# A change to a kernel

A Trainium2 kernel in raw Bass. Each change is traced through the code before it is run; then its result is given, and at the end why.

## The inputs

From the reference program:

~~~python
D_MODEL = 1024
BATCH = 1
SEQ = 256
DEPTH = 2
GRID_W = 64
NA_HEADS = 8
NA_HEAD_DIM = 64
NA_WIDTH = NA_HEADS * NA_HEAD_DIM
NA_WIN_ROWS = 8
NA_WIN_COLS = 16
NA_COL_BLOCK = NA_WIN_COLS
NA_KEY_COL_BLOCK = 2 * NA_WIN_COLS
DIFF_HEADS = 4
DIFF_HEAD_DIM = 64
DIFF_QK_WIDTH = DIFF_HEADS * 2 * DIFF_HEAD_DIM
DIFF_V_WIDTH = DIFF_HEADS * 2 * DIFF_HEAD_DIM
MLA_HEADS = 8
MLA_NOPE_DIM = 64
MLA_ROPE_DIM = 32
MLA_V_DIM = 64
MLA_Q_RANK = 384
MLA_KV_RANK = 256
MLA_WIDTH = MLA_HEADS * MLA_V_DIM
N_BRANCH = 3
BRANCH_WIDTH = 512
D_IN = 3 * NA_WIDTH + 2 * DIFF_QK_WIDTH + DIFF_V_WIDTH + MLA_Q_RANK + MLA_KV_RANK + MLA_ROPE_DIM + N_BRANCH * D_MODEL
D_FF = -(-8 * D_MODEL // (3 * 256)) * 256
ROPE_THETA = 500000.0
DIFF_ROT_DIM = DIFF_HEAD_DIM // 4
Q_BLOCK = 128
DN_ALPHA = (2 * DEPTH) ** 0.25
DN_BETA = (8 * DEPTH) ** -0.25
LN_EPS = 1e-5
RMS_EPS = 1e-6
CHUNK = 128
N_HEADS = 8
N_KV_HEADS = 2
HEAD_DIM = 64
GQA_GROUP = N_HEADS // N_KV_HEADS
SG_HEADS = 8
CONV_W = 3
def setup_inputs(seed=0):
    out = dict(first_inputs(seed))
    for name, value in second_inputs(seed + 1).items():
        if name != "x":
            out[name + "_2"] = value
    return out
def setup_inputs(seed=0):
    import zlib
    import numpy as np
    out = dict(_drawn_inputs(seed))
    spreads = {}
    factors = {'b_gate': 8.0,
     'na_rpb': 8.0,
     'diff_subln_g': 8.0,
     'mla_q_norm_g': 8.0,
     'mla_kv_norm_g': 8.0,
     'w_mla_qb': 3.157,
     'k_norm_g_2': 2.686,
     'sg_norm_g_2': 3.865,
     'conv_b_2': 3.826}
    for name, (base, spread) in spreads.items():
        noise = np.random.default_rng([zlib.crc32(name.encode()), seed]).standard_normal(out[name].shape)
        drawn = base * np.exp(spread * noise) if base else spread * noise
        out[name] = __import__('jax').numpy.asarray(drawn.astype(out[name].dtype))
    for name, factor in factors.items():
        out[name] = (out[name] * factor).astype(out[name].dtype)
    return out
~~~

## The kernel

This version passes the check below. Parts that the changes do not touch are left out, as marked.

~~~python
from contextlib import ExitStack
from collections import defaultdict, namedtuple
from itertools import chain
import math
import concourse.bass as bass
from concourse import mybir
F32 = mybir.dt.float32
F32R = mybir.dt.float32r
BF16 = mybir.dt.bfloat16
ALU = mybir.AluOpType
ACT = mybir.ActivationFunctionType
AX = mybir.AxisListType
P = 128
S = 256
D = 1024
DEPTH = 2
RING = 3
SPLIT = 4
PIECE = 2048
FF = 2816
FC = 256
NSTEP = FF // FC
# ... lines 23 to 31 left out
SBUF = (
    ("raw", [P, RING, PIECE], F32), ("whi", [P, SPLIT, PIECE], F32R), ("wlo", [P, SPLIT, PIECE], F32R),
    ("x", [P, 2, D], F32), ("xT", [P, 8, 2, S], F32R),
    ("aTh", [P, 4, S], F32R), ("aTl", [P, 4, S], F32R), ("bTh", [P, 5, S], F32R), ("bTl", [P, 5, S], F32R),
    ("proj", [P, 2, PROJ], F32), ("gate", [P, 2, 2 * D], F32), ("vec", [P, 2 * D], F32),
    ("rpb", [P, 8, 2, S], F32), ("qk", [P, 2, 2 * S], F32), ("prob", [P, 4, 2, S], F32),
# ... lines 38 to 42 left out
SEMS = (
    "raw0", "raw1", "raw2",
    "w_hi", "w_lo", "w_used",
    "th0_sum",
    "free0", "free1", "free2",
    "x_in", "x_in2", "par", "vec", "lay", "gate_b", "gate_b2", "ln_in", "stored",
# ... lines 49 to 59 left out
    "up_in", "up_low", "up_read", "up_silu", "up_out", "hidden", "h_turned", "h_hi", "h_lo", "x_sum",
    "tables", "vv_squared", "sg_in", "sg_mixed", "o_turned", "o_hi", "o_lo", "conv_w", "conv_up", "conv_in", "conv_sum", "conv_silu", "conv_out", "conv_low", "conv_read", "conv_root",
)
Sems = namedtuple("Sems", SEMS)
Tensors = namedtuple("Tensors", [n for n, _, _ in SBUF] + ["ps", "down", "cw", "sgw", "brow", "xTh", "xTl"])
Kernel = namedtuple("Kernel", "nc t out m s raws free size first after call bank halves seen")
class Count(defaultdict):
    def __init__(self):
        super().__init__(int)
# ... lines 69 to 79 stand in the diff
        seq += [((1, L, "n", j), (PIECE, PIECE)) for j in range(3)]
        seq += [((1, L, "d", j), (PIECE, PIECE)) for j in range(2)]
        seq += [((1, L, "lq"), (4 * MLA_Q,) * 2), ((1, L, "lkv"), (4 * (MLA_KV + MLA_R),) * 2)]
        seq += [((1, L, "d", 2), (PIECE, PIECE))]
        seq += [((1, L, "g", 0, j), (PIECE, PIECE)) for j in range(2)]
        seq += [((1, L, "q", j), (3 * 384,)) for j in range(2)]
        seq += [((1, L, "kv", j), (2 * 512,)) for j in range(2)]
        seq += [((1, L, "b", 0, j), (PIECE,)) for j in range(2)]
        seq += [((1, L, "g", 1, j), (PIECE, PIECE)) for j in range(2)]
        seq += [((1, L, "b", 1, j), (PIECE,)) for j in range(2)]
# ... lines 90 to 100 stand in the diff
def build(nc, t, out):
    first, after, call, size = {}, {}, {}, []
    for name, pieces in gemm_names():
        first[name], after[name], call[name] = len(size), len(size) + len(pieces), len(call) + 1
        size += pieces
    with ExitStack() as ctx:
        sb = [ctx.enter_context(nc.sbuf_tensor(name, shape, dt)) for name, shape, dt in SBUF]
        ps = ctx.enter_context(nc.psum_tensor("ps", [P, 8, 512], F32))
# ... lines 109 to 114 left out
        k = Kernel(nc, t, out, m, s, (s.raw0, s.raw1, s.raw2), (s.free0, s.free1, s.free2), size, first, after, call,
# ... lines 116 to 121 left out
def sync_program(k):
    SP, t, m, s = k.nc.sync, k.t, k.m, k.s
    n = Count()
    def load_piece(src, kts, width, src2=None):
# ... lines 126 to 130 left out
        elif kts > 1:
# ... lines 132 to 141 left out
    def load_ffn(b, w_in, w_out, L):
        wi = w_in[L].rearrange("(k p) n -> p k n", p=P)
        wo = w_out[L].rearrange("(k p) n -> p k n", p=P)
        def load_up(c):
            for kt in (0, 4):
                load_piece(wi[:, kt:kt + 4, c * FC:(c + 1) * FC], 4, 2 * FC,
                           wi[:, kt:kt + 4, c * FC + FF:(c + 1) * FC + FF])
        def load_down(c):
            load_piece(wo[:, 2 * c:2 * c + 2, :], 2, D)
        for c in range(b):
            load_up(c)
        for c in range(b, NSTEP):
            load_up(c)
            load_down(c - b)
        for c in range(NSTEP - b, NSTEP):
            load_down(c)
    def load_block(w, kts, c0, width):
        load_piece(w.rearrange("(k p) n -> p k n", p=P)[:, kts[0]:kts[1], c0:c0 + width], kts[1] - kts[0], width)
    def load_parameters(L):
        for dst, src in ((m.pcol[:], t["pcol2"][L]), (m.sgw, t["sgw"][L]),
                         (m.brow, t["brow2"][L:L + 1, :].broadcast_to([P, 640]))):
            SP.dma_start(dst, src).then_inc(s.par, 16)
    def out_of_psum(name):
        for th in range(2):
# ... lines 166 to 168 left out
    for dst, src in ((m.ident[:], t["ident"]), (m.rope[:], t["rope"].rearrange("(h p) c -> p h c", p=P))):
        SP.dma_start(dst, src).then_inc(s.par, 16)
    for L in range(DEPTH):
# ... lines 172 to 203 left out
        for j in range(2):
            for kt in (0, 4):
                load_block(t["w_out"][L], (kt, kt + 4), j * 512, 512)
        for j in range(2):
            out_of_psum((1, L, "g", 2, j))
        SP.dma_start(m.vec[:, 0:D], t["ln1_g"][L:L + 1, :].broadcast_to([P, D])).then_inc(s.ln_in, 16)
        SP.dma_start(m.vec[:, D:2 * D], t["ln1_b"][L:L + 1, :].broadcast_to([P, D])).then_inc(s.ln_in, 16)
# ... lines 211 to 217 stand in the diff
    for L in range(DEPTH):
        w2 = t["w_in_2"][L].rearrange("(k p) n -> p k n", p=P)
        for c0 in (0, 512, VV2, U2):
            if c0 == 512:
                load_piece(w2[:, :, c0:c0 + 256], 8, 256)
            else:
                for kt in (0, 4):
# ... lines 225 to 228 left out
        load_ffn(2, t["w_up_2"], t["w_down_2"], L)
# ... lines 230 to 232 left out
    for th in range(2):
# ... lines 234 to 236 left out
def pool_program(k):
    PO, t, m, s = k.nc.gpsimd, k.t, k.m, k.s
    n = Count()
    def rsqrt(sem, dst, hv, mul, eps, out=None):
        PO.wait_ge(sem, n.up(sem.name))
        PO.tensor_scalar(dst, dst, mul, eps, ALU.mult, ALU.add).then_inc(s.pool_step, 1)
        PO.wait_ge(s.pool_step, n.up("step"))
        PO.tensor_tensor(dst, dst, hv, ALU.pow).then_inc(out or s.rstd, 1)
    def rsqrt_moment(th):
        PO.wait_ge(s.moments, n.up("moments"))
        dst = m.small[:, th:th + 1]
        PO.tensor_scalar(dst, m.mv[:, th, 1:2], 1.0, LN_EPS, ALU.mult, ALU.add).then_inc(s.pool_step, 1)
# ... lines 249 to 253 left out
    for th in range(2):
# ... lines 255 to 257 left out
    def rope_tables(L):
        PO.wait_ge(s.par, 32 + 48 * (L + 1))
        if L:
            PO.wait_ge(s.rotated, 2 * DEPTH + 2 * L)
        else:
            PO.dma_start(m.cw, t["conv"][0]).then_inc(s.conv_w, 16)
# ... lines 264 to 273 left out
    for L in range(DEPTH):
# ... lines 275 to 293 left out
    for L in range(DEPTH):
# ... lines 295 to 303 left out
        for th in range(2):
            rsqrt(s.x_sq, *rows(28 + th, 1), 1.0 / D, RMS_EPS, out=s.x_root)
        if L + 1 < DEPTH:
            PO.wait_ge(s.conv_sum, 2 * NSTEP * (L + 1))
            PO.dma_start(m.cw, t["conv"][L + 1]).then_inc(s.conv_w, 16)
def tensor_program(k):
    PE, m, s = k.nc.tensor, k.m, k.s
    ps = m.ps
    n = Count()
    def gemm(name, kts, outs, width, stat, first=True, last=True, toff=0, ths=(0, 1), parts=None, before=None):
        i0 = k.first[name]
        views = []
        for i, c in enumerate(kts):
            w = c * width * len(outs(0))
            views.append([x[:, (i0 + i) % SPLIT, 0:w].rearrange("p (k n w) -> p k n w", k=c, w=width)
                          for x in (m.whi, m.wlo)])
        for th in ths:
            kt = 0
            for i, c in enumerate(kts):
                if parts is not None and i not in parts:
                    kt += c
                    continue
                hi, lo = views[i]
                if th == 0:
                    PE.wait_ge(s.w_lo, i0 + i + 1)
                for j in range(c):
                    if before:
                        before(th, kt)
                    ah = stat[0][:, toff + kt, th * P:(th + 1) * P]
                    al = stat[1][:, toff + kt, th * P:(th + 1) * P]
                    for b, o in enumerate(outs(th)):
                        PE.matmul(o, ah, hi[:, j, b], start=first and kt == 0, stop=False)
                    for b, o in enumerate(outs(th)):
                        PE.matmul(o, ah, lo[:, j, b], start=False, stop=False)
                    for b, o in enumerate(outs(th)):
                        mm = PE.matmul(o, al, hi[:, j, b], start=False, stop=last and j == c - 1 and i == len(kts) - 1)
                    kt += 1
                    if th == 0 and i == len(kts) - 1 and j == c - 1:
                        mm.then_inc(s.th0_sum, 1)
                    if th == 1 and j == c - 1:
                        mm.then_inc(s.w_used, 1)
                        n.up("pieces")
    def by_features(name, before, first, joined=True):
        i0 = k.first[name]
        for pair in range(2):
            for kt in range(8):
                slot, j, end = (i0 + kt // 4) % SPLIT, kt % 4, kt == 7
                before(pair, kt)
                if pair == 0 and j == 0:
                    PE.wait_ge(s.w_lo, i0 + kt // 4 + 1)
                for f in (2 * pair, 2 * pair + 1):
                    o, b = j * 2 * FC + f * P, f ^ first
                    hi, lo = [x[:, slot, o:o + P] for x in (m.whi, m.wlo)]
                    if not joined:
                        PE.matmul(ps[:, b, 0:S], hi, m.xTh[:, kt], start=kt == 0, stop=False)
                        PE.matmul(ps[:, b, 0:S], lo, m.xTh[:, kt], start=False, stop=False)
                        mm = PE.matmul(ps[:, b, 0:S], hi, m.xTl[:, kt], start=False, stop=end)
                        continue
                    if not end:
                        PE.matmul(ps[:, b, :], hi, m.xT[:, kt], start=kt == 0, stop=False)
                    mm = PE.matmul(ps[:, b, 0:S], lo, m.xTh[:, kt], start=False, stop=False)
                    if end:
                        mm = PE.matmul(ps[:, b, :], hi, m.xT[:, kt], start=False, stop=True)
                if pair == 0 and end:
                    mm.then_inc(s.th0_sum, 1)
                if pair == 1 and j == 3:
                    mm.then_inc(s.w_used, 1)
                    n.up("pieces")
    def wide(banks, width):
        return lambda th: [ps[:, banks[th], 0:width]]
    def narrow(th):
        return [ps[:, 4 + 2 * th + b, :] for b in range(2)]
    xT, aT, bT = (m.xTh, m.xTl), (m.aTh, m.aTl), (m.bTh, m.bTl)
# ... lines 377 to 381 left out
        bank = ps[:, 4 + 2 * th + n4, :].rearrange("p (k s) -> p k s", k=4)
        for kt in range(4):
# ... lines 384 to 386 left out
    def turn_x(th, n4, ready=None):
        if ready:
            bank, nth = k.bank[ready, th]
            PE.wait_ge(k.free[bank], nth)
        else:
            PE.wait_ge(s.normed, n.up("normed"))
        x_lo[th, n4] = turn_quarter(x_cols, th, n4)
    def x_ready(th, kt):
        if kt in (0, 4):
# ... lines 396 to 404 left out
    def half(name, th, kts, width, stat, toff=0, before=None):
        i0, b = k.first[name], next_bank(name, th)
        o, kt = ps[:, b, 0:width], 0
        for i, count in enumerate(kts):
            hi, lo = [x[:, (i0 + i) % SPLIT, 0:count * width].rearrange("p (k w) -> p k w", k=count)
# ... lines 410 to 412 left out
            for j in range(count):
# ... lines 414 to 416 left out
                end = j == count - 1 and i == len(kts) - 1
# ... lines 418 to 423 left out
                if th == 1 and j == count - 1:
                    mm.then_inc(s.w_used, 1)
# ... lines 426 to 429 left out
    def chunk(name, kts, width, stat, toff=0, before=None):
# ... lines 431 to 434 left out
        for th in range(2):
# ... lines 436 to 458 left out
        for th in range(2):
# ... lines 460 to 470 left out
        for kt in range(2):
# ... lines 472 to 478 left out
        for kt in range(2):
# ... lines 480 to 485 left out
    def end_in_bank_2(left):
        last = n["halves"]
# ... lines 488 to 492 left out
    def bank_free(b):
        PE.wait_ge(k.free[b], used[b])
# ... lines 495 to 499 left out
        k.bank[name, th] = (b, used[b])
        return b
    PE.wait_ge(s.par, 32)
# ... lines 503 to 506 left out
    for L in range(DEPTH):
        def cols(*name):
            return chunk((1, L, *name), (4, 4), 512, xT)
        def branch(i, j, stat, before=None):
# ... lines 511 to 520 left out
        for i, (j, th, before) in enumerate(((0, 0, x_ready), (1, 0, x_ready_turn), (0, 1, x_ready), (1, 1, None))):
# ... lines 522 to 570 left out
        def pairs_ready(m0):
            def ready(th, kt):
# ... lines 573 to 658 left out
        ready = pairs_ready(m0)
        def half_done(th, kt):
            ready(th, kt)
            if (th, kt) == (1, 0):
                mark((1, L, "w", "first"))
        for width in branch(2, 0, aT, half_done):
# ... lines 665 to 675 left out
        for width in branch(2, 1, aT, half_way):
# ... lines 677 to 686 left out
            if (th, kt) == (1, 0):
                PE.wait_ge(s.turn_lo, turned[3])
        def w_turn(th, kt):
            if kt == 2:
                for n4 in range(2):
                    turn_x(0, n4)
        for i, (j, th, before) in enumerate(((0, 0, merged_ready), (1, 0, None), (0, 1, merged_ready), (1, 1, w_turn))):
# ... lines 694 to 712 stand in the diff
            if (th, kt) == (0, 7):
                turn_x(1, 0)
            if (th, kt) == (1, 0):
                turn_x(1, 1)
# ... lines 717 to 762 stand in the diff
            if kt in ((1, 2), (5, 6))[L == 0]:
                turn_x(1, kt - (1, 5)[L == 0])
        for i, (name, kts, width, th, before) in enumerate((("q", (4, 4), 512, 0, x_ready), ("k", (8,), 256, 0, x_ready_turn),
                                                            ("q", (4, 4), 512, 1, x_ready), ("k", (8,), 256, 1, None))):
            for kt, _ in enumerate(half((2, L, name), th, kts, width, xT, before=before)):
                if (i, kt) == (2, 4):
                    mark((2, L, "q", "half"))
# ... lines 770 to 782 left out
        for th in range(2):
# ... lines 784 to 809 left out
        fill = filler((2, L, "at"), chain(chunk((2, L, "u"), (4, 4), 512, xT), sg_mix(0), sg_mix(1), sg_turn(0), sg_turn(1),
                                          *[chunk((2, L, "s", j), (4,), 512, bT, before=sg_ready) for j in range(2)]), 1000)
# ... lines 812 to 817 left out
        def turn_weights(i):
# ... lines 819 to 821 left out
            for kt in range(2):
                for th in range(2):
                    mm = PE.transpose(ps[:, 5, kt * S + th * P:kt * S + (th + 1) * P],
                                      m.prob[:, i % 4, th, kt * P:(kt + 1) * P], m.ident[:])
# ... lines 826 to 874 left out
        for i, (j, th, before) in enumerate(((0, 0, outputs_ready), (1, 0, None), (0, 1, out_turn), (1, 1, None))):
# ... lines 876 to 893 left out
        def up(c, before=None):
            gemm((2, L, "up", c), (4, 4), wide((0, 1), 2 * FC), 2 * FC, xT, before=before)
        def up_features(c):
            def ready(pair, kt):
# ... lines 898 to 901 left out
                elif kt == 0:
                    PE.wait_ge(s.conv_read, 2 * (NSTEP - 2) * L + 2 * (c - 2) + pair + 1)
# ... lines 904 to 906 left out
        def down(c, th, before=None):
            if not th:
                PE.wait_ge(s.h_lo, n.up("h_lo"))
            gemm((2, L, "dn", c), (2,), narrow, 512, aT, first=c == 0, last=c == NSTEP - 1, toff=c % 2 * 2, ths=(th,),
                 before=before)
# ... lines 912 to 922 left out
        up(0, before=up_turn)
# ... lines 924 to 931 left out
def scalar_program(k):
    AC, t, m, s = k.nc.scalar, k.t, k.m, k.s
    ps = m.ps
    n = Count()
    def split_to(pieces):
        while n["split"] < min(pieces, len(k.size)):
            i = n.up("split") - 1
            slot, w = i % RING, k.size[i]
            AC.wait_ge(k.raws[slot], 32 * (i // RING + 1))
            if i >= SPLIT:
                AC.wait_ge(s.w_used, i - SPLIT + 1)
            AC.activation(m.whi[:, i % SPLIT, 0:w], m.raw[:, slot, 0:w], ACT.Copy).then_inc(s.w_hi, 1)
    def split(times=1):
        split_to(n["split"] + times)
    def turn_hi_quarter(th, n4, scale=1.0):
# ... lines 947 to 951 left out
        for n4 in range(2):
# ... lines 953 to 955 left out
        for kt in range(4):
# ... lines 957 to 959 left out
    def wait_sum(name, th):
        if th:
            AC.wait_ge(s.w_used, k.after[name])
        else:
            AC.wait_ge(s.th0_sum, k.call[name])
    def evict(name, th):
        L, kind = name[1:3]
        bank, nth = k.bank[name, th]
# ... lines 968 to 998 left out
        if kind in ("n", "d"):
# ... lines 1000 to 1002 left out
            AC.activation(m.proj[:, th, c0:c0 + 512], o, ACT.Copy, scale=scale).then_inc(free, 1)
        if kind in ("lq", "lkv"):
# ... lines 1005 to 1009 left out
            AC.activation(m.proj[:, th, c0:c0 + width], o[:, 0:width], ACT.Copy).then_inc(free, 1)
# ... lines 1011 to 1014 left out
        if kind == "q":
            wait_sum(name, th)
            AC.activation(m.proj[:, th, name[3] * 384:name[3] * 384 + 384], o[:, 0:384], ACT.Copy).then_inc(free, 1)
        if kind == "kv":
            c0 = 768 + name[3] * 384
            wait_sum(name, th)
            AC.activation(m.proj[:, th, c0:c0 + 384].rearrange("p (h e) -> p h e", e=96)[:, :, 0:64],
                          o.rearrange("p (h e) -> p h e", e=P)[:, :, 0:64], ACT.Copy).then_inc(s.k_out, 1)
# ... lines 1023 to 1026 left out
        for name, th in ended:
# ... lines 1028 to 1030 left out
        for name, th in ended:
# ... lines 1032 to 1043 left out
    def probs_out(p0, i, m_free):
# ... lines 1045 to 1047 left out
        AC.activation(m.probT[:, i % 2, :], ps[:, 5, :], ACT.Copy).then_inc(s.probs_out, 1)
    def pair_hi(m0, g):
        AC.wait_ge(s.pairs_mixed, m0 + g + 1)
        AC.activation(m.aTh[:, g, :], ps[:, 7, (g % 2) * S:(g % 2 + 1) * S], ACT.Copy).then_inc(s.pair_hi, 1)
    def outputs_hi(kts, bank):
        AC.wait_ge(s.o_turned, n.up("o_turned"))
        for i, kt in enumerate(kts):
            a = AC.activation(m.aTh[:, kt, :], ps[:, bank, i * S:(i + 1) * S], ACT.Copy, scale=m.pcol[:, kt:kt + 1])
        a.then_inc(s.o_hi, 1)
    def blocks_hi(dst, nkt, bank0, koff=0, gain=None):
        for b in range((nkt + 1) // 2):
# ... lines 1059 to 1061 left out
            if gain is None:
                AC.activation(dst[:, koff + 2 * b:koff + 2 * b + len(kts), :], bank[:, 0:len(kts), :],
                              ACT.Copy).then_inc(s.turn_hi, 1)
            else:
                for kt in kts:
                    AC.activation(dst[:, koff + kt, :], bank[:, kt % 2, :], ACT.Copy, scale=gain(kt)).then_inc(s.turn_hi, 1)
    def out_squares(col, c0):
        for th in range(2):
# ... lines 1070 to 1078 left out
    for L in range(DEPTH):
# ... lines 1080 to 1107 left out
        blocks_hi(m.bTh, 3, 3, gain=lambda kt: m.pcol[:, kt:kt + 1])
        blocks_hi(m.bTh, 2, 5, koff=3, gain=lambda kt: m.pcol[:, 3 + kt:4 + kt])
# ... lines 1110 to 1113 left out
        for g in range(5):
# ... lines 1115 to 1122 left out
            if g:
                AC.wait_ge(s.heads_mixed, n.up("diff"))
                for th in range(2):
# ... lines 1126 to 1128 left out
                    y = AC.activation(m.proj[:, th, C + 1024 + P * (g - 1):C + 1024 + P * g], o, ACT.Copy, scale=ri)
# ... lines 1130 to 1135 left out
        blocks_hi(m.bTh, 4, 3, gain=lambda kt: m.pcol[:, 6:7])
# ... lines 1137 to 1152 left out
        w0 = k.first[1, L, "w", 0]
        catch(1, L, "w", "first", ahead=0)
# ... lines 1155 to 1164 left out
        up0 = k.first[1, L, "up", 0]
# ... lines 1166 to 1170 left out
        def up_in(c):
            AC.wait_ge(s.w_used, k.after[1, L, "up", c])
            if n["h_turned"]:
                AC.wait_ge(s.h_turned, n["h_turned"])
            AC.activation(m.gate[:, :, 0:FC], ps[:, 0:2, 0:FC], ACT.Silu).then_inc(s.up_in, 1)
        def up_in_half(c, th):
            if th:
                AC.wait_ge(s.w_used, k.after[1, L, "up", c])
            else:
                AC.wait_ge(s.th0_sum, k.call[1, L, "up", c])
# ... lines 1181 to 1226 stand in the diff
            turn_hi_quarter(0, 1)
            split_to(later + 4)
        else:
            AC.wait_ge(s.par, 80)
            turn_hi_gains(0, 0, 16)
            split_to(later + 3)
            turn_hi_gains(0, 1, 16)
    for L in range(DEPTH):
# ... lines 1235 to 1240 left out
        for n4 in range(2):
# ... lines 1242 to 1250 left out
        s0 = k.first[2, L, "s", 0]
        rounded = s0 + 1, s0 + 2, s0 + 2, s0 + 2, s0 + 3
        catch(2, L, "at", 0, 0, ahead=0)
        for g in range(5):
# ... lines 1255 to 1269 left out
            for j in range(2):
                i, head = 2 * g + j, 4 * j + g
                if g < 4:
# ... lines 1273 to 1275 left out
                    for th in range(2):
                        col = 32 + 8 * th + head
                        e = AC.activation(m.prob[:, i % 4, th, :], ps[:, 3 + j, th * S:(th + 1) * S], ACT.Exp,
# ... lines 1279 to 1293 left out
        for n4 in range(2):
# ... lines 1295 to 1297 left out
        for n4 in range(2):
            turn_hi_gains(1, n4, 24)
        for th in range(2):
# ... lines 1301 to 1306 left out
        conv = m.proj[:, 0, 1024:2048].rearrange("p (f s) -> p f s", f=4)
# ... lines 1308 to 1310 left out
        def centre(c, src, pair):
            for f in (2 * pair, 2 * pair + 1):
                w = m.cw[:, c, f, :]
                e = AC.activation(conv[:, f, :], src[:, f, :], ACT.Identity, bias=w[:, 3:4], scale=w[:, 1:2])
            e.then_inc(s.conv_in, 1)
        def low_out(c, pair):
            wait_sum((2, L, "up", c), pair)
            if c > 1 or L:
                AC.wait_ge(s.conv_read, 2 * (NSTEP - 2) * L + 2 * min(c - 1, NSTEP - 2) + pair - 1)
            fs = slice(2 * pair, 2 * pair + 2)
# ... lines 1321 to 1327 stand in the diff
            AC.wait_ge(s.conv_out, NSTEP * L + c + 1)
            AC.wait_ge(s.w_used, k.after[2, L, "dn", c - 2] if c > 1 else k.after[2, L, "a", 1])
            AC.activation(m.aTh[:, c % 2 * 2:c % 2 * 2 + 2, :], act2, ACT.Copy).then_inc(s.h_hi, 1)
        AC.wait_ge(s.x_root, 4 * L + 4)
        AC.wait_ge(s.conv_w, 16 * (L + 1))
        up = (2, L, "up", 0)
        for th in range(2):
            wait_sum(up, th)
            AC.activation(up4[:, th, :], ps[:, th, :], ACT.Copy, scale=m.small[:, 28 + th:29 + th]).then_inc(s.conv_up, 1)
            split_to(k.after[up] - 1 + th + SPLIT)
        AC.wait_ge(s.h_turned, n.up("h_turned"))
        for pair in range(2):
            centre(0, turned, pair)
        gate_silu()
        AC.wait_ge(s.h_turned, n.up("h_turned"))
        AC.activation(m.proj[:, 1, 0:S], ps[:, 6, 0:S], ACT.Copy).then_inc(s.conv_root, 1)
        for c in range(1, NSTEP):
# ... lines 1345 to 1348 left out
            if c < NSTEP - 1:
                split_to(k.after[up] - 1 + SPLIT)
# ... lines 1351 to 1354 left out
            split_to(k.after[up] - (c == NSTEP - 1) + SPLIT)
# ... lines 1356 to 1358 left out
            if c == NSTEP - 1:
                hidden_hi(c)
                split_to(k.after[up] + SPLIT)
            if c > 1:
                split_to(k.after[2, L, "dn", c - 2] + SPLIT)
        split_to(k.after[2, L, "dn", NSTEP - 2] + SPLIT)
        if L + 1 < DEPTH:
            AC.wait_ge(s.par, 32 + 48 * (L + 2))
            for n4 in range(2):
                turn_hi_gains(0, n4, 16)
def vector_program(k):
    DV, m, s = k.nc.vector, k.m, k.s
    ps = m.ps
# ... lines 1372 to 1375 left out
    def split_to(pieces):
        while n["split"] < min(pieces, len(k.size)):
            i = n.up("split") - 1
            slot, w = i % RING, k.size[i]
            DV.wait_ge(s.w_hi, i + 1)
            DV.tensor_tensor(m.wlo[:, i % SPLIT, 0:w], m.raw[:, slot, 0:w], m.whi[:, i % SPLIT, 0:w].bitcast(F32),
                             ALU.subtract).then_inc(s.w_lo, 1)
    def split(times=1):
        split_to(n["split"] + times)
# ... lines 1385 to 1389 left out
    def apply(th, n4s=(0, 1)):
        if 0 in n4s:
            DV.wait_ge(s.rstd, n.up("rstd"))
        for n4 in n4s:
            c = slice(n4 * 512, n4 * 512 + 512)
            then(DV.scalar_tensor_tensor(out=m.x[:, th, c], in0=m.x[:, th, c], scalar=m.mv[:, th, 0:1], in1=m.vec[:, c],
                                         op0=ALU.subtract, op1=ALU.mult))
            DV.scalar_tensor_tensor(out=m.x[:, th, c], in0=m.x[:, th, c], scalar=m.small[:, th:th + 1],
                                    in1=m.vec[:, D + n4 * 512:D + n4 * 512 + 512], op0=ALU.mult,
                                    op1=ALU.add).then_inc(s.normed, 1)
    def turn_lo_quarter(th, n4, scale=1.0):
        h = m.xTh[:, 4 * n4:4 * n4 + 4, th * P:(th + 1) * P]
        DV.wait_ge(s.turn_hi, n.up("turn_hi"))
        DV.scalar_tensor_tensor(out=m.xTl[:, 4 * n4:4 * n4 + 4, th * P:(th + 1) * P],
                                in0=ps[:, 4 + 2 * th + n4, :].rearrange("p (k s) -> p k s", k=4), scalar=scale,
                                in1=h.bitcast(F32), op0=ALU.mult, op1=ALU.subtract).then_inc(s.turn_lo, 1)
    def turn_lo(th):
        for n4 in range(2):
            turn_lo_quarter(th, n4)
    def turn_lo_gains(th, n4, col):
        DV.wait_ge(s.turn_hi, n.up("turn_hi"))
        for kt in range(4 * n4, 4 * n4 + 4):
            o = slice(th * P, (th + 1) * P)
            a = DV.scalar_tensor_tensor(out=m.xTl[:, kt, o], in0=ps[:, 4 + 2 * th + n4, kt % 4 * P:(kt % 4 + 1) * P],
                                        scalar=m.pcol[:, col + kt:col + kt + 1], in1=m.xTh[:, kt, o].bitcast(F32), op0=ALU.mult,
                                        op1=ALU.subtract)
        a.then_inc(s.turn_lo, 1)
    def wait_sum(name, th):
        if th:
            DV.wait_ge(s.w_used, k.after[name])
# ... lines 1420 to 1422 left out
        for th in range(2):
            bank, nth = k.bank[name, th]
            DV.wait_ge(k.free[bank], nth)
    def evict(name, th):
        L, kind = name[1:3]
        bank, nth = k.bank[name, th]
# ... lines 1429 to 1445 left out
        if kind in ("s", "a"):
# ... lines 1447 to 1452 left out
            DV.scalar_tensor_tensor(out=x, in0=o, scalar=m.small[:, col:col + 1], in1=x, op0=ALU.mult, op1=ALU.add).then_inc(free, 1)
# ... lines 1454 to 1457 left out
        if kind == "g":
# ... lines 1459 to 1465 left out
            DV.tensor_tensor(m.gate[:, th, c0:c0 + 512], o, m.vec[:, v0:v0 + 512], ALU.add).then_inc(free, 1)
# ... lines 1467 to 1471 left out
        if kind == "b":
# ... lines 1473 to 1476 left out
            DV.scalar_tensor_tensor(out=g, in0=g, scalar=1.0, in1=o, op0=ALU.add, op1=ALU.mult).then_inc(free, 1)
            if i:
                both = m.gate[:, th, j * 512:j * 512 + 512]
                DV.wait_ge(free, nth)
                add = DV.tensor_tensor(both, both, g, ALU.add)
                if i == 2:
                    add.then_inc(s.merged, 1)
        if kind == "w":
            x = m.x[:, th, name[3] * 512:name[3] * 512 + 512]
            wait_sum(name, th)
            DV.scalar_tensor_tensor(out=x, in0=x, scalar=ALPHA, in1=o, op0=ALU.mult, op1=ALU.add).then_inc(free, 1)
# ... lines 1488 to 1491 left out
        for name, th in k.halves[n["halves"]:halves]:
# ... lines 1493 to 1555 left out
        then(DV.scalar_tensor_tensor(out=m.ri[:, 2 * g + 1, :], in0=m.ri[:, 2 * g + 1, :], scalar=m.small[:, 8:9],
                                     in1=m.rs[:, 2 * g, :], op0=ALU.mult, op1=ALU.mult))
        p1, p2 = m.prob[:, 2 * g % 4], m.prob[:, (2 * g + 1) % 4]
        for th in range(2):
# ... lines 1560 to 1562 left out
    def pair_lo(g):
        DV.wait_ge(s.pair_hi, n.up("pair_hi"))
        DV.tensor_tensor(m.aTl[:, g, :], ps[:, 7, (g % 2) * S:(g % 2 + 1) * S], m.aTh[:, g, :].bitcast(F32),
                         ALU.subtract).then_inc(s.pair_out, 1)
    def blocks_lo(lo, hi, nkt, bank0, koff=0, gain=None):
        for b in range((nkt + 1) // 2):
            kts = range(2 * b, min(2 * b + 2, nkt))
            bank = ps[:, bank0 + b, :].rearrange("p (k s) -> p k s", k=2)
            if gain is None:
                sl = slice(koff + 2 * b, koff + 2 * b + len(kts))
                DV.wait_ge(s.turn_hi, n.up("turn_hi"))
                DV.tensor_tensor(lo[:, sl, :], bank[:, 0:len(kts), :], hi[:, sl, :].bitcast(F32),
                                 ALU.subtract).then_inc(s.turn_lo, 1)
            else:
                DV.wait_ge(s.turn_hi, n.up("turn_hi", len(kts)))
                for kt in kts:
                    DV.scalar_tensor_tensor(out=lo[:, koff + kt, :], in0=bank[:, kt % 2, :], scalar=gain(kt),
                                            in1=hi[:, koff + kt, :].bitcast(F32), op0=ALU.mult,
                                            op1=ALU.subtract).then_inc(s.turn_lo, 1)
# ... lines 1582 to 1590 left out
        for i, kt in enumerate(kts):
# ... lines 1592 to 1596 left out
    for n4 in range(2):
        stats(0, n4)
    for L in range(DEPTH):
# ... lines 1600 to 1619 left out
        DV.tensor_reduce(m.small[:, 4:6], lp, AX.X, ALU.add).then_inc(s.lam, 1)
# ... lines 1621 to 1650 left out
        blocks_lo(m.bTl, m.bTh, 3, 3, gain=lambda kt: m.pcol[:, kt:kt + 1])
        blocks_lo(m.bTl, m.bTh, 2, 5, koff=3, gain=lambda kt: m.pcol[:, 3 + kt:4 + kt])
# ... lines 1653 to 1681 left out
        blocks_lo(m.bTl, m.bTh, 4, 3, gain=lambda kt: m.pcol[:, 6:7])
# ... lines 1683 to 1699 left out
        w0 = k.first[1, L, "w", 0]
        catch(1, L, "w", "first", ahead=0)
# ... lines 1702 to 1704 left out
        turn_lo_quarter(0, 0, 0.5)
        split_to(w0 + 2)
        catch(1, L, "w", 2, ahead=0)
        turn_lo_quarter(1, 0, 0.5)
        turn_lo_quarter(0, 1, 0.5)
        split_to(w0 + 3)
        turn_lo_quarter(1, 1, 0.5)
        split_to(w0 + 4)
        catch(1, L, "w", 3)
        up0 = k.first[1, L, "up", 0]
# ... lines 1715 to 1721 left out
        def add_down(th, name):
            if th:
                DV.wait_ge(s.w_used, k.after[name])
            else:
                DV.wait_ge(s.th0_sum, k.call[name])
            DV.scalar_tensor_tensor(out=m.x[:, th], in0=m.x[:, th], scalar=ALPHA, in1=m.down[:, th], op0=ALU.mult,
                                    op1=ALU.add).then_inc(s.x_sum, 1)
            DV.wait_ge(s.x_sum, n.up("x_sum"))
        hid = m.gate[:, :, 0:FC]
        def hidden():
            DV.wait_ge(s.up_in, n.up("up_in"))
            DV.tensor_tensor(hid, hid, ps[:, 0:2, FC:2 * FC], ALU.mult).then_inc(s.hidden, 1)
        def hidden_half(th):
# ... lines 1735 to 1744 stand in the diff
        hidden_half(0)
# ... lines 1746 to 1801 stand in the diff
        apply(1)
    for L in range(DEPTH):
        split_to(k.after[2, L, "k"])
        catch(2, L, "q", 0, ahead=SPLIT - 1)
        for n4 in range(2):
            turn_lo_gains(1, n4, 16)
        catch(2, L, "q", 1)
# ... lines 1809 to 1818 left out
        DV.tensor_reduce(root_k, sq[:, :, 8:10, :], AX.X, ALU.add).then_inc(s.qk_sq, 1)
        DV.tensor_reduce(root_q, sq[:, :, 0:8, :].rearrange("p t h d -> p t h d"), AX.X, ALU.add).then_inc(s.qk_sq, 1)
        DV.wait_ge(s.qk_sq, 2 * L + 2)
        DV.wait_ge(s.tables, L + 1)
        def rotate_rows(th, c0, heads, i):
# ... lines 1824 to 1829 left out
            DV.tensor_tensor(x5[:, :, :, 0, :], x5[:, :, :, 0, :], w5[:, :, :, 1, :], ALU.subtract)
            return DV.tensor_tensor(x5[:, :, :, 1, :], x5[:, :, :, 1, :], w5[:, :, :, 0, :], ALU.add)
        for th in range(2):
            rotate_rows(th, 512, 2, 1)
        for th in range(2):
# ... lines 1835 to 1840 left out
        split_to(k.first[2, L, "u"] + 1)
# ... lines 1842 to 1859 left out
        s0 = k.first[2, L, "s", 0]
# ... lines 1861 to 1863 left out
        DV.tensor_reduce(root_v, sv, AX.X, ALU.add).then_inc(s.vv_sq, 1)
# ... lines 1865 to 1903 left out
        for n4 in range(2):
# ... lines 1905 to 1907 left out
        for n4 in range(2):
            turn_lo_gains(1, n4, 24)
        feats = m.proj[:, 0, 0:1024].rearrange("p (f s) -> p f s", f=4)
        conv = m.proj[:, 0, 1024:2048].rearrange("p (f s) -> p f s", f=4)
# ... lines 1912 to 1924 left out
        def features_out(c, pair):
            wait_sum((2, L, "up", c), pair)
            fs = slice(2 * pair, 2 * pair + 2)
            DV.wait_ge(s.conv_root, L + 1)
            if c == NSTEP - 1:
                DV.tensor_tensor(feats[:, fs, :], ps[:, 2 - 2 * pair:4 - 2 * pair, 0:S], roots, ALU.mult).then_inc(s.conv_up, 1)
                return
            DV.wait_ge(s.conv_low, n.up("conv_low"))
            DV.tensor_tensor(feats[:, fs, :], ps[:, 2 - 2 * pair:4 - 2 * pair, 0:S], lows[:, fs, :], ALU.add).then_inc(s.conv_read, 1)
            DV.wait_ge(s.conv_read, n.up("conv_read"))
            DV.tensor_tensor(feats[:, fs, :], feats[:, fs, :], roots, ALU.mult).then_inc(s.conv_up, 1)
        def hidden():
            DV.wait_ge(s.conv_silu, n.up("conv"))
            DV.wait_ge(s.conv_sum, 2 * n["conv"])
            DV.tensor_tensor(act2, act2, conv[:, 2:4, :], ALU.mult).then_inc(s.conv_out, 1)
        def hidden_lo(c):
            hb = slice(c % 2 * 2, c % 2 * 2 + 2)
            DV.wait_ge(s.h_hi, n.up("h_hi"))
            DV.tensor_tensor(m.aTl[:, hb, :], act2, m.aTh[:, hb, :].bitcast(F32), ALU.subtract).then_inc(s.h_lo, 1)
        split_to(k.after[2, L, "up", 0] + SPLIT)
        for pair in range(2):
# ... lines 1946 to 1962 left out
        for th in range(2):
            if th:
                DV.wait_ge(s.w_used, k.after[2, L, "dn", NSTEP - 1])
            else:
                DV.wait_ge(s.th0_sum, k.call[2, L, "dn", NSTEP - 1])
            for n4 in range(2):
                o = slice(n4 * 512, n4 * 512 + 512)
                DV.tensor_tensor(m.x[:, th, o], m.x[:, th, o], m.down[:, th, o], ALU.add).then_inc(s.normed, 1)
            if not th and L + 1 < DEPTH:
                DV.wait_ge(s.par, 32 + 48 * (L + 2))
# ... lines 1973 to 2034 left out
~~~

## The check

Each version is built for the chip and then run in the instruction-level simulator with its race detector on. The run must end, and the outputs must be finite and agree with the reference within bounds. A version can fail by a data race, a semaphore race, a deadlock, NaN or inf, wrong values, a read of memory that it has not written, or a refusal by the build. The simulator fills memory that was never written with NaN and refuses most reads of bytes that still belong to an earlier tile.

## Change 1, to the kernel above

~~~diff
--- before.py
+++ after.py
@@ -69,11 +69,15 @@
     def up(self, name, n=1):
         self[name] += n
         return self[name]
-def ffn_names(b, L):
-    seq = [((b, L, "up", c), (PIECE, PIECE)) for c in range(b)]
-    for c in range(b, NSTEP):
-        seq += [((b, L, "up", c), (PIECE, PIECE)), ((b, L, "dn", c - b), (PIECE,))]
-    return seq + [((b, L, "dn", c), (PIECE,)) for c in range(NSTEP - b, NSTEP)]
+def ffn_names(b, L, lag):
+    seq = [((b, L, "up", c), (PIECE, PIECE)) for c in range(lag)]
+    for c in range(lag, NSTEP):
+        seq += [((b, L, "up", c), (PIECE, PIECE)), ((b, L, "dn", c - lag), (PIECE,))]
+    return seq + [((b, L, "dn", c), (PIECE,)) for c in range(NSTEP - lag, NSTEP)]
+def hidden_blocks(m, c):
+    if c % 3 < 2:
+        return [x[:, c % 3 * 2:c % 3 * 2 + 2, :] for x in (m.aTh, m.aTl)]
+    return [x[:, 0:2, :] for x in (m.bTh, m.bTl)]
 def gemm_names():
     seq = []
     for L in range(DEPTH):
@@ -90,11 +94,11 @@
         seq += [((1, L, "g", 2, j), (PIECE, PIECE)) for j in range(2)]
         seq += [((1, L, "b", 2, j), (PIECE,)) for j in range(2)]
         seq += [((1, L, "w", j), (PIECE, PIECE)) for j in range(2)]
-        seq += ffn_names(1, L)
+        seq += ffn_names(1, L, 2)
     for L in range(DEPTH):
         seq += [((2, L, "q"), (PIECE, PIECE)), ((2, L, "k"), (8 * 256,)), ((2, L, "vv"), (PIECE, PIECE)), ((2, L, "u"), (PIECE, PIECE))]
         seq += [((2, L, name, j), (PIECE,)) for name in "sa" for j in range(2)]
-        seq += ffn_names(2, L)
+        seq += ffn_names(2, L, 2)
     return seq
 def spread(ap, shape, axis=1):
     return ap.unsqueeze(axis).broadcast_to(shape)
@@ -211,7 +215,7 @@
         if L + 1 == DEPTH:
             SP.wait_ge(s.merged, 4 * DEPTH)
             load_parameters(0)
-        load_ffn(1, t["w_ffn_in"], t["w_ffn_out"], L)
+        load_ffn(2, t["w_ffn_in"], t["w_ffn_out"], L)
         SP.wait_ge(s.normed, 8 * L + 8)
         SP.dma_start(m.vec[:, 0:D], t["ln_g"][L + 1:L + 2, :].broadcast_to([P, D])).then_inc(s.vec, 16)
         SP.dma_start(m.vec[:, D:2 * D], t["ln_b"][L + 1:L + 2, :].broadcast_to([P, D])).then_inc(s.vec, 16)
@@ -694,19 +698,19 @@
             for width in half((1, L, "w", j), th, (4, 4), 512, xT, before=before):
                 pass
             mark((1, L, "w", 3 + i))
-        def h_turn(ths=(0, 1)):
-            b = ps[:, 2, :].rearrange("p (k s) -> p k s", k=2)
+        def h_turn(bank):
+            b = ps[:, bank, :].rearrange("p (k s) -> p k s", k=2)
             PE.wait_ge(s.hidden, n.up("hidden"))
             for kt in range(2):
-                for th in ths:
+                for th in range(2):
                     mm = PE.transpose(b[:, kt, th * P:(th + 1) * P], gate_cols(kt, th), m.ident[:])
             mm.then_inc(s.h_turned, 1)
         end = NSTEP - 1
         def up(c, ths=(0, 1), parts=None, before=None):
             gemm((1, L, "up", c), (4, 4), wide((0, 1), 2 * FC), 2 * FC, xT, ths=ths, parts=parts, before=before)
         def down(c, ths=(0, 1), before=None):
-            gemm((1, L, "dn", c), (2,), narrow, 512, aT, first=c == 0, last=c == NSTEP - 1, toff=c % 2 * 2,
-                 ths=ths, before=before)
+            gemm((1, L, "dn", c), (2,), narrow, 512, hidden_blocks(m, c), first=c == 0, last=c == NSTEP - 1, ths=ths,
+                 before=before)
         def up_turn(th, kt):
             if kt == 0:
                 bank_free(th)
@@ -717,46 +721,33 @@
             x_ready(th, kt)
         def h_ready():
             PE.wait_ge(s.h_lo, n.up("h_lo"))
-        def last_turn(th, kt):
-            if kt == 2:
-                h_turn((0,))
+        def last_x_turn(th, kt):
+            turn_x(0, kt)
         up(0, before=up_turn)
         PE.wait_ge(s.hidden, n.up("hidden"))
         up(1, (0,))
-        bank_free(2)
-        h_turn()
+        h_turn(4)
         up(1, (1,))
-        h_ready()
-        down(0)
-        h_turn()
-        reads = 2 * (end - 2) * L
-        for c in range(2, end):
+        reads = 2 * (NSTEP - 2) * L
+        for c in range(2, NSTEP):
             def ready(pair, kt):
-                if kt == 0 and c > 2:
+                if c == 2 and not pair:
+                    if kt == 0:
+                        bank_free(2)
+                    if kt == 5:
+                        h_turn(5)
+                elif c > 2 and kt == 0:
                     PE.wait_ge(s.up_read, reads + 2 * (c - 3) + pair + 1)
-                elif kt == 0 and pair:
-                    PE.wait_ge(s.h_lo, n["h_lo"] + 1)
-            by_features((1, L, "up", c), ready, 0)
+            by_features((1, L, "up", c), ready, 2)
+            if c < end:
+                h_ready()
+                down(c - 2)
+        for c in range(NSTEP - 3, NSTEP):
             h_ready()
-            down(c - 1)
-        PE.wait_ge(s.up_read, reads + 2 * (end - 2))
-        up(end, (0,))
-        h_ready()
-        down(end - 1, (0,))
-        up(end, (1,), (0,), before=last_turn)
-        h_ready()
-        down(end, (0,))
-        up(end, (1,), (1,))
-        def last_half_turn(th, kt):
-            if kt == 1:
-                h_turn((1,))
-        def first_x_turn(th, kt):
-            if kt == 1:
-                turn_x(0, 0)
-        down(end - 1, (1,), last_half_turn)
-        h_ready()
-        down(end, (1,), first_x_turn)
-        turn_x(0, 1)
+            down(c, (0,))
+        down(NSTEP - 3, (1,))
+        down(NSTEP - 2, (1,))
+        down(NSTEP - 1, (1,), last_x_turn)
     for L in range(DEPTH):
         def x_ready_turn(th, kt):
             x_ready(th, kt)
@@ -1181,46 +1172,43 @@
                 if n["h_turned"]:
                     AC.wait_ge(s.h_turned, n["h_turned"])
             AC.activation(m.gate[:, th, 0:FC], ps[:, th, 0:FC], ACT.Silu).then_inc(s.up_in, 1)
-        def h_hi(t=slice(0, S), b=0):
+        def h_hi(c):
             AC.wait_ge(s.h_turned, n.up("h_turned"))
-            AC.activation(m.aTh[:, b:b + 2, t], ps[:, 2, :].rearrange("p (k s) -> p k s", k=2)[:, :, t], ACT.Copy).then_inc(s.h_hi, 1)
+            AC.activation(m.aTh[:, 2 * c:2 * c + 2, :], ps[:, 4 + c, :].rearrange("p (k s) -> p k s", k=2), ACT.Copy).then_inc(s.h_hi, 1)
         turn_hi(1)
         split_to(up0 + 4)
         up_in_half(0, 0)
         split()
         up_in_half(0, 1)
         split()
-        h_hi()
+        h_hi(0)
         def low_out(c, pair):
             wait_sum((1, L, "up", c), pair)
-            AC.activation(m.prob[:, 2 + pair], ps[:, 2 * pair:2 * pair + 2, S:2 * S], ACT.Copy).then_inc(s.up_low, 1)
+            AC.activation(m.prob[:, 2 + pair], ps[:, 2 - 2 * pair:4 - 2 * pair, S:2 * S], ACT.Copy).then_inc(s.up_low, 1)
         def gate_silu():
             AC.wait_ge(s.up_read, n.up("up_read", 2) - 1)
             AC.activation(m.prob[:, 0], m.prob[:, 0], ACT.Silu).then_inc(s.up_silu, 1)
         def features_hi(c):
             AC.wait_ge(s.up_out, n.up("up_out"))
-            AC.wait_ge(s.w_used, k.after[1, L, "dn", c - 2])
-            AC.activation(m.aTh[:, c % 2 * 2:c % 2 * 2 + 2, :], m.prob[:, 1], ACT.Copy).then_inc(s.h_hi, 1)
+            if c > 2:
+                AC.wait_ge(s.w_used, k.after[1, L, "dn", c - 3])
+            AC.activation(hidden_blocks(m, c)[0], m.prob[:, 1], ACT.Copy).then_inc(s.h_hi, 1)
         split()
         up_in(1)
-        split()
-        h_hi(b=2)
-        split()
-        for c in range(2, NSTEP - 1):
+        h_hi(1)
+        for c in range(2, NSTEP):
+            up = (1, L, "up", c)
             low_out(c, 0)
             gate_silu()
-            split()
+            split_to(k.after[up] - 1 + SPLIT)
             low_out(c, 1)
-            split()
+            if c < NSTEP - 1:
+                split_to(k.after[up] + SPLIT)
             features_hi(c)
-            split()
+            if c < NSTEP - 1:
+                split_to(k.after[1, L, "dn", c - 2] + SPLIT)
         later = k.after[1, L, "dn", NSTEP - 1]
-        up_in_half(NSTEP - 1, 0)
-        h_hi(slice(0, P))
-        split_to(later + 1)
-        up_in_half(NSTEP - 1, 1)
         split_to(later + 2)
-        h_hi(slice(P, S))
         if L + 1 < DEPTH:
             turn_hi_quarter(0, 0)
             split_to(later + 3)
@@ -1321,7 +1309,7 @@
             AC.activation(lows[:, fs, :], ps[:, 2 - 2 * pair:4 - 2 * pair, S:2 * S], ACT.Copy).then_inc(s.conv_low, 1)
         def gate_silu():
             if n["conv"]:
-                AC.wait_ge(s.h_lo, DEPTH * (NSTEP + 1) + n["conv"])
+                AC.wait_ge(s.h_lo, DEPTH * NSTEP + n["conv"])
             AC.wait_ge(s.conv_sum, 2 * n.up("conv") - 1)
             AC.activation(act2, conv[:, 0:2, :], ACT.Silu).then_inc(s.conv_silu, 1)
         def hidden_hi(c):
@@ -1735,10 +1723,10 @@
             h = m.gate[:, th, 0:FC]
             DV.wait_ge(s.up_in, n.up("up_in"))
             DV.tensor_tensor(h, h, ps[:, th, FC:2 * FC], ALU.mult).then_inc(s.hidden, 1)
-        def h_lo(t=slice(0, S), b=0):
+        def h_lo(c):
             DV.wait_ge(s.h_hi, n.up("h_hi"))
-            DV.tensor_tensor(m.aTl[:, b:b + 2, t], ps[:, 2, :].rearrange("p (k s) -> p k s", k=2)[:, :, t],
-                             m.aTh[:, b:b + 2, t].bitcast(F32), ALU.subtract).then_inc(s.h_lo, 1)
+            DV.tensor_tensor(m.aTl[:, 2 * c:2 * c + 2, :], ps[:, 4 + c, :].rearrange("p (k s) -> p k s", k=2),
+                             m.aTh[:, 2 * c:2 * c + 2, :].bitcast(F32), ALU.subtract).then_inc(s.h_lo, 1)
         apply(1)
         turn_lo(1)
         split_to(up0 + 3)
@@ -1746,56 +1734,51 @@
         split_to(up0 + 4)
         hidden_half(1)
         split(2)
-        h_lo()
+        h_lo(0)
         def features_out(c, pair):
             wait_sum((1, L, "up", c), pair)
             DV.wait_ge(s.up_low, n.up("up_low"))
             if pair and c > 2:
                 DV.wait_ge(s.h_lo, n["h_hi"])
-            DV.tensor_tensor(m.prob[:, pair], ps[:, 2 * pair:2 * pair + 2, 0:S], m.prob[:, 2 + pair], ALU.add).then_inc(s.up_read, 1)
+            DV.tensor_tensor(m.prob[:, pair], ps[:, 2 - 2 * pair:4 - 2 * pair, 0:S], m.prob[:, 2 + pair], ALU.add).then_inc(s.up_read, 1)
         def features_gated():
             DV.wait_ge(s.up_silu, n.up("up_silu"))
             DV.wait_ge(s.up_read, 2 * n["up_silu"])
             DV.tensor_tensor(m.prob[:, 1], m.prob[:, 1], m.prob[:, 0], ALU.mult).then_inc(s.up_out, 1)
         def features_lo(c):
-            hb = slice(c % 2 * 2, c % 2 * 2 + 2)
+            hi, lo = hidden_blocks(m, c)
             DV.wait_ge(s.h_hi, n.up("h_hi"))
-            DV.tensor_tensor(m.aTl[:, hb, :], m.prob[:, 1], m.aTh[:, hb, :].bitcast(F32), ALU.subtract).then_inc(s.h_lo, 1)
+            DV.tensor_tensor(lo, m.prob[:, 1], hi.bitcast(F32), ALU.subtract).then_inc(s.h_lo, 1)
         split()
         hidden()
-        split()
-        h_lo(b=2)
-        split()
-        for c in range(2, NSTEP - 1):
+        h_lo(1)
+        for c in range(2, NSTEP):
+            up = (1, L, "up", c)
             features_out(c, 0)
-            split()
+            split_to(k.after[up] - 1 + SPLIT)
             features_out(c, 1)
             features_gated()
-            split()
+            if c < NSTEP - 1:
+                split_to(k.after[up] + SPLIT)
             features_lo(c)
-            split()
+            if c < NSTEP - 1:
+                split_to(k.after[1, L, "dn", c - 2] + SPLIT)
         later = k.after[1, L, "dn", NSTEP - 1]
-        hidden_half(0)
-        h_lo(slice(0, P))
         split_to(later + 1)
         add_down(0, (1, L, "dn", NSTEP - 1))
-        hidden_half(1)
         for n4 in range(2):
             stats(0, n4)
-        h_lo(slice(P, S))
         DV.wait_ge(s.vec, 32 * (L + 2))
         apply(0)
-        if L + 1 < DEPTH:
-            turn_lo_quarter(0, 0)
-        else:
-            DV.wait_ge(s.par, 80)
-            turn_lo_gains(0, 0, 16)
         split_to(later + 2)
+        for n4 in range(2):
+            if L + 1 < DEPTH:
+                turn_lo_quarter(0, n4)
+            else:
+                if not n4:
+                    DV.wait_ge(s.par, 80)
+                turn_lo_gains(0, n4, 16)
         add_down(1, (1, L, "dn", NSTEP - 1))
-        if L + 1 < DEPTH:
-            turn_lo_quarter(0, 1)
-        else:
-            turn_lo_gains(0, 1, 16)
         for n4 in range(2):
             stats(1, n4)
         split_to(later + 3 + (L + 1 < DEPTH))
~~~

### Trace

1. The hunks in order.
- `ffn_names` takes `lag`. `hidden_blocks` cycles the hidden tiles over aTh/aTl[0:2], [2:4] and bTh/bTl[0:2].
- Block 1 now uses lag 2; block 2 keeps 2.
- `load_ffn(2, ...)` sets the DMA order for block 1.
- Tensor: `h_turn(bank)` uses banks 4 and 5 in place of bank 2. `down` reads `hidden_blocks`, `by_features` gets `first=2`, and the tail is rewritten.
- Scalar: `h_hi(c)` reads bank 4+c. `low_out` banks are swapped, `features_hi` waits on dn c-3, and `split_to` targets replace `split()`.
- The block 2 constant on `h_lo` becomes `DEPTH * NSTEP`.
- Vector: `h_lo(c)`, `features_out` banks, `features_lo`, and the tail order.

2. Piece order, with u = first piece of up 0. up0 is u, u+1. up1 is u+2, u+3. up2 is u+4, u+5. dn0 is u+6, up3 is u+7, u+8, and dn1 is u+9. The end is up10, dn8, dn9, dn10. `load_ffn(2)` loads up0, up1, then up c and down c-2, then down 9 and 10. The loop emits up 10 and down 8 last, so names and loads agree.

3. Semaphore totals per layer.
- `h_lo`: two `h_lo(c)` plus nine `features_lo` give 11. Tensor waits are eight for c=2..9 plus three in the tail, also 11. `DEPTH * NSTEP` = 22 matches.
- `hidden`: two halves plus one give 3. Tensor counts one before up 1, one in `h_turn(4)` and one in `h_turn(5)`, also 3.
- `h_turned`: 2 increments and 2 counted waits.
- `up_read`: 18 per layer, matching `2 * (NSTEP - 2) * L`.

4. Does up 2 overwrite banks still being read? Pair 0 has f^2 = 2, 3, with `bank_free(2)` at kt 0. Bank 3's earlier attention scores were read before the normed x was turned for up 0. Pair 1 writes banks 0 and 1 with no wait of its own, but `h_turn(5)` at pair 0, kt 5 waits for `hidden` = 3. That increment follows the Silu read and the multiply of `ps[:, 0:2]`. Closed.

5. Gate reuse: `up_in(1)` rewrites `gate[:, :, 0:FC]` after `AC.wait_ge(s.h_turned, n["h_turned"])`, which is 1 in layer 0 and increments after the bank 4 transposes. Closed.

6. Are banks 4 and 5 free for the turns? They held x of token half 0. up 0 waited for its split through `x_ready`. Nothing later in the printed code writes them before `h_turn`. Closed on the way in.

7. Are banks 4 and 5 free on the way out? `narrow(0)` gives banks 4 and 5, so down 0 for th=0 writes both, starting with `start=True`. The tensor queue for c=2 is: `by_features` of up 2, with `h_turn(5)` inside it, then `h_ready()`, then `down(0)`. The `h_ready` at c=2 is the first of its layer, so in layer 0 it waits for `h_lo` >= 1. That value is posted by `h_lo(0)`, the read of bank 4. The read of bank 5 by `h_lo(1)` posts value 2, which is first waited for at c=3, after down 0 was issued.

8. Could another wait in down 0 cover bank 5? The `gemm` waits `s.w_lo` >= u+7. On Vector the order is `split_to(up0 + 4)`, `hidden_half(1)`, `split(2)` to u+6, `h_lo(0)`, `split()` to u+7, `hidden()`, `h_lo(1)`. If an earlier left-out line had split further, the low half of piece u+6 would only come sooner. The increment that satisfies the wait therefore precedes `h_lo(1)` and says nothing about it. On Scalar `split()` for u+6 likewise comes before `up_in(1)` and `h_hi(1)`.

9. Could pair 1 of up 2 supply the order? `ready` does nothing for c=2 with pair 1, and `by_features` waits on `w_lo` only for pair 0. `h_turn(5)` waited on `hidden`, which comes before the transposes and so before the bank 5 reads. The `up_read` waits start at c=3. No edge runs from `h_hi(1)` or `h_lo(1)` to down 0.

10. The conflicting accesses are then Scalar's copy and Vector's subtract from `ps[:, 5, :]` against the tensor write of `ps[:, 5, :]` in down 0. The Trainium skill's PSUM page says different engines touching one bank and quadrant together collide, with no arbitration by the hardware, and asks for a semaphore guard by bank. Some sixteen kt steps of matmuls minus five sit between the turn and down 0, so the reads may often finish first, but time is not an order. Layer 1 repeats it with `h_lo` 12 against 13.

11. Hidden tile reuse: `features_hi(3)` writes aTh[0:2] after waiting for dn0. `features_hi(2)` writes bTh[0:2], whose branch use ended before the "w" gemms. `features_hi(4)` waits for dn1. `features_lo` follows each `h_hi`. Closed.

12. Prob buffers: `low_out(3, 0)` rewrites prob[2] after `gate_silu` of c=2 saw the pair 0 `up_read`. prob[3] is rewritten after `up_out`, which follows the pair 1 read. prob[1] is guarded by the `h_lo` wait for c > 2. Closed.

13. Does the split schedule deadlock? At c=2, `split_to(u+6-1+4)` = u+9 needs `w_used` u+5, given by pair 1 of up 2. `split_to(u+11)` needs dn0 done, which needs only `h_lo` 1. At c=10, `split_to` reaches T = `later`, needing `w_used` T-4, the first piece of up 10. T+1 needs T-3, all of up 10. T+2 needs dn8 of th 1, issued before `last_x_turn` waits for `normed`. No cycle.

14. Tail banks: `turn_x(0, kt)` writes banks 4 and 5 after `normed` from `apply(0)`, which follows `add_down(0)`. The running sums of th 1 are in banks 6 and 7. Closed.

15. Ranking: everything else traced closes. The bank 5 reads of hidden block 1 are not ordered before down 0 starts there, in both layers and whatever the timing. A race detector is expected to report this at the first down 0, before any output comparison.

Verdict before the run: it fails with a data race (chance of passing: 7 in 100).

### Result

The version failed with a data race.

~~~text
PsumBankConflict: PSUM bank conflict (core 0): PE WRITE(ps) and the earlier Activation READ(ps) both use PSUM bank 5, partitions 0-31, and nothing orders them: the earlier instruction is Activation instruction #211 and engine PE is only synchronized with Activation instructions through #210.
Prior Instruction I-9762 : ACT Activation wait:S[h_turned]>=2 out=[dt.float32r@aTh_set+512:[[1024, 128], [1, 512]]] in=[dt.float32@ps_set+2560:[[4096, 128], [1, 512]], 0, 1, 0] func=ActivationFunctionType.Copy  update:S[h_hi]++1
Current Instruction I-1804 :  PE Matmult out=[dt.float32@ps_set+2560:[[4096, 128], [1, 512]]] in=[dt.float32r@whi_set+512:[[8192, 128], [1, 512]], dt.float32r@aTh_set:[[1024, 128], [1, 128]]] start_tensor_calc=True stop_tensor_calc=False tile_size=(128, 128) tile_position=(0, 0) 
~~~

## Trying a fix

Steps 7 to 10 found this: the Matmult is down(0) starting bank 5, and Activation #211 is h_hi(1), released by h_turned 2. PE's h_lo wait of 1 covers only h_hi(0), hence #210. The repair must put h_lo(1), which follows h_hi(1), before down(0) in both layers.

~~~diff
--- before.py
+++ after.py
@@ -742,4 +742,6 @@
             if c < end:
                 h_ready()
+                if c == 2:
+                    PE.wait_ge(s.h_lo, n["h_lo"] + 1)
                 down(c - 2)
         for c in range(NSTEP - 3, NSTEP):
~~~

Before down(0) PE now waits for h_lo 2 in layer 0 and 13 in layer 1, after both readers of bank 5. The wait leaves the counter alone, so totals stay 11 per layer. h_lo(1) needs only piece u+6 split, up 1 finished and h_turn(5), all issued earlier, so no cycle appears. The remaining risk is a second fault that the race hid, in the reordered tail or a left-out line. Chance of passing: 88 in 100.

The patched version passed the check.

The run confirms that the bank 5 fault is gone and that no second one shows in the simulator; the patched version was not run on a chip. The patch cures the fault and gives up only the overlap of down(0) with the reads of hidden block 1. One correction: "hence #210" is false, since PE's `hidden` wait in `h_turn(5)` already reached `up_in(1)`, which follows `h_hi(0)`.

## Why change 1 failed

The deciding rule is in the Trainium skill's PSUM page: engines sharing a bank and quadrant need a semaphore. By that page a chip does not arbitrate, so an overlap raises an error and damages the reads, and a matmul landing before the reads replaces the hidden values. How often this happens is not run. The old kernel turned into bank 2, which `narrow` never names.

The trace in hindsight. The verdict before the run was right. Step 7 decided it, and steps 8 and 9 hold in shutting the other routes through `w_lo`, pair 1 and `up_read`.

The message names the Scalar read of step 10. The Vector read is the same fault by the code but is not in the message, and the unguarded repeat in layer 1 was not reached by the failing run. The patched version keeps what steps 2 to 6 and 11 to 14 closed. Step 4, on the attention scores in bank 3, and step 6, on `x_ready`, rested on left-out lines. So did step 11's word on when the branches last used bTh.

To carry over. When a change moves scratch output into PSUM banks that a later accumulation also writes, check, for every bank that the accumulation writes, that its first matmul there is ordered after the last read of that bank, by a wait on a semaphore value posted by that read or by something ordered after it. A wait that covers one of the banks need not cover the others.
